# A change to a kernel

A Trainium2 kernel in raw Bass for eight cores. Each change is traced through the code before it is run; then its result is given, and at the end why.

## The inputs

From the reference program:

~~~python
D_MODEL = 1024
BATCH = 1
SEQ = 1024
DEPTH = 1
N_POOL_GROUPS = 4
POOL_WINDOWS = (2, 4, 8, 16)
D_POOL = D_MODEL // 2
POOL_GROUP_DIM = D_POOL // N_POOL_GROUPS
HEAD_DIM = 64
D_ATTN = D_MODEL - D_POOL
N_HEADS = D_ATTN // HEAD_DIM
D_MIX = D_POOL + D_ATTN
D_IN = D_POOL + 3 * D_ATTN
D_FF = ((8 * D_MODEL // 3 + 255) // 256) * 256
CONV_WIDTH = 3
Q_BLOCK = 128
N_MOD = 6
EPS = 1e-6
kernel_name = "hybrid_pool_stickbreaking_convffn_adaln"
_drawn_inputs = setup_inputs
def setup_inputs(seed: int = 0) -> dict:
    key = jax.random.key(seed)
    ks = jax.random.split(key, 20)
    f32 = jnp.float32
    n = lambda k, shape, s: jax.random.normal(k, shape, f32) * s
    return {
        "x": n(ks[0], (BATCH, SEQ, D_MODEL), 1.0),
        "c": n(ks[1], (BATCH, D_MODEL), 1.0),
        "ada_w": n(ks[2], (DEPTH, D_MODEL, N_MOD * D_MODEL), 0.5 * D_MODEL ** -0.5),
        "ada_b": n(ks[3], (DEPTH, N_MOD * D_MODEL), 0.02),
        "norm1_g": 1.0 + n(ks[4], (DEPTH, D_MODEL), 0.05),
        "w_in": n(ks[5], (DEPTH, D_MODEL, D_IN), D_MODEL ** -0.5),
        "pool_w": n(ks[6], (DEPTH, N_POOL_GROUPS, POOL_GROUP_DIM, POOL_GROUP_DIM), POOL_GROUP_DIM ** -0.5),
        "pool_b": n(ks[7], (DEPTH, N_POOL_GROUPS, POOL_GROUP_DIM), 0.02),
        "pool_scale": 1.0 + n(ks[8], (DEPTH, D_POOL), 0.1),
        "q_norm_g": 1.0 + n(ks[9], (DEPTH, HEAD_DIM), 0.05),
        "k_norm_g": 1.0 + n(ks[10], (DEPTH, HEAD_DIM), 0.05),
        "attn_out_g": 1.0 + n(ks[11], (DEPTH, N_HEADS, HEAD_DIM), 0.05),
        "w_out": n(ks[12], (DEPTH, D_MIX, D_MODEL), D_MIX ** -0.5),
        "norm2_g": 1.0 + n(ks[13], (DEPTH, D_MODEL), 0.05),
        "w_up": n(ks[14], (DEPTH, D_MODEL, 2 * D_FF), D_MODEL ** -0.5),
        "conv_w": n(ks[15], (DEPTH, CONV_WIDTH, 2 * D_FF), CONV_WIDTH ** -0.5),
        "conv_b": n(ks[16], (DEPTH, 2 * D_FF), 0.02),
        "w_down": n(ks[17], (DEPTH, D_FF, D_MODEL), D_FF ** -0.5),
    }
def setup_inputs(seed=0):
    import zlib
    import numpy as np
    out = dict(_drawn_inputs(seed))
    spreads = {}
    factors = {'norm1_g': 3.821,
     'pool_b': 8.0,
     'pool_scale': 3.098,
     'q_norm_g': 8.0,
     'k_norm_g': 8.0,
     'attn_out_g': 5.294,
     'norm2_g': 3.852,
     'conv_b': 8.0}
    for name, (base, spread) in spreads.items():
        noise = np.random.default_rng([zlib.crc32(name.encode()), seed]).standard_normal(out[name].shape)
        drawn = base * np.exp(spread * noise) if base else spread * noise
        out[name] = __import__('jax').numpy.asarray(drawn.astype(out[name].dtype))
    for name, factor in factors.items():
        out[name] = (out[name] * factor).astype(out[name].dtype)
    return out
~~~

## The kernel

This version passes the check below. Parts that the changes do not touch are left out, as marked.

~~~python
from contextlib import ExitStack
import numpy as np
import concourse.bass as bass
from concourse import mybir
F32 = mybir.dt.float32
F32R = mybir.dt.float32r
BF16 = mybir.dt.bfloat16
ALU = mybir.AluOpType
ACT = mybir.ActivationFunctionType
AXIS = mybir.AxisListType
P = 128
CORES = 8
# ... lines 13 to 17 left out
POOL_WINDOWS = (2, 4, 8, 16)
HEADS, HD = 8, 64
PAIRS = HEADS * HD // P
DFF = 2816
FT = DFF // P
NB = S // P
CONV_HALO = 2
HALO = 18
RUN = P // 2
HQ, SEG = RUN + CONV_HALO, RUN + HALO
Q, OWN = 2 * HQ, 2 * SEG
QOFF = HALO - CONV_HALO
EPS = 1e-6
MASKED = -1e30
CH = 1024
HALF = 512
STEPS = NB + 1
# ... lines 35 to 40 stand in the diff
SCALE1, SHIFT1, GATE1, SHIFT2, SCALE2, GATE2 = range(6)
ADA_ORDER = (1, 0, 2, 3, 4, 5)
QUARTERS, GATE2_STEPS = 4, 3
KEYS_FIRST, VALUES_FIRST = (1, 2, 3, 4, 0), 3
EARLY = len(KEYS_FIRST)
X_ORDER = (1, 2, 0, 3, 4, 5, 6, 7)
X_NTH = {b: n + 1 for n, b in enumerate(X_ORDER)}
K_NTH = {b: n + 1 for n, b in enumerate(KEYS_FIRST + (5, 6, 7))}
KBUFS = 5
XBUFS = 5
# ... lines 51 to 57 stand in the diff
SUMS_BESIDE = (19, 20)
SUMS_IN = tuple(tuple(range(a, b)) for a, b in ((21, 22), (22, 24), (24, 26), (26, 28), (28, 31), (31, 34), (34, 37), (37, 38), (38, 40)))
OUT_FIRST = 5
GATE2_IN = {6: 0, 9: 1, 12: 2, 15: 3}
FIRST = (("c", KT), ("ident", P))
HEAD = (("scale1_b", KT), ("n1", KT), ("q_g", 1), ("k_g", 1))
PAR = (("of_a", len(MIXED)), ("of_b", len(MIXED)), ("bias_a", len(MIXED)), ("bias_b", len(MIXED)), ("last_a", FIRST_IN),
       ("goes_on", FIRST_IN), ("valid", 1), ("ada_b", 5 * KT), ("n2", KT), ("pool_b", GROUPS), ("pool_s", GROUPS),
       ("out_g", PAIRS), ("conv_w", 3 * 2 * FT), ("conv_b", 2 * FT))
TAB = (("headavg", P), ("tri", P), ("keep", Q), ("invcnt", GROUPS * Q))
TAB2 = (("masks", MASKED_STEPS * HQ),)
def columns_of(fields):
    cols, end = {}, 0
    for name, n in fields:
        cols[name] = slice(end, end + n)
        end += n
    return cols, end
# ... lines 75 to 77 left out
TAB_COL, TAB_END = columns_of(TAB)
# ... lines 79 to 95 left out
OWN_SLOT = {("xr", 5): 1, ("xr", 6): 0, ("xr", 7): 1, ("ada", 38): 0, ("ada", 39): 1}
RING0 = 5
RING1 = 16
def hybrid_layer(nc, w, cb, head, xb, xr, xo, first, par, tab, tab2, g2b, pw, out):
    with ExitStack() as ctx:
        base = (nc.sbuf_base + 31) // 32 * 32
        top = [base]
        def at(name, shape, dt, off):
            return nc.alloc_sbuf_tensor_at(name, shape, dt, offset=off)
        def take(nbytes):
            off = top[0]
            top[0] = (off + nbytes + 31) // 32 * 32
            assert top[0] <= 229368, top[0]
            return off
        def new(name, shape, dt=F32):
            n = 4 if dt != BF16 else 2
            for d in shape[1:]:
# ... lines 113 to 118 stand in the diff
        mask_b = new("mask_b", [P, MASKED_STEPS, HQ], BF16)
        c_act, c_row, head_sb = new("c_act", [P, KT]), new("c_row", [P, D])[:, :], new("first_params", [P, HEAD_END])
        mod_sum = new("mod_sum", [P, 5 * KT])
        modc = new("modc", [P, 5 * KT])
        gain = new("gain", [P, 2 * KT])
        qk_gain = new("qk_gain", [P, 1])
        x_own = new("x_own", [P, KT, OWN])
        ring = [new(f"ring{j}", [P, CH]) for j in range(RING0)]
        kv_at = take(4 * KT * HALF * 4)
        wk_hi, wk_lo, wv_hi, wv_lo = (at(name, [P, KT, HALF], F32R, kv_at + KT * HALF * 4 * j)
                                      for j, name in enumerate(("wk_hi", "wk_lo", "wv_hi", "wv_lo")))
        ring += [at(f"ring{RING0 + j}", [P, CH], F32, kv_at + 4 * CH * j) for j in range(RING1)]
        x_at = take(2 * XBUFS * KT * P * 4)
        x_buf = lambda name, j, shape, dt, off=0: at(name, shape, dt, x_at + 4 * KT * P * j + off)
        x_hi = [x_buf(f"x_hi{b}", X_HOME[b][0], [P, KT, P], F32R) for b in range(NB)]
        x_lo = [x_buf(f"x_lo{b}", X_HOME[b][1], [P, KT, P], F32R) for b in range(NB)]
        x_raw = [x_buf(f"x_raw{b}", X_HOME[b][1], [P, CH], F32) for b in range(NB)]
        v_rows = [x_buf(f"v_rows{b}", XBUFS + b % 4, [P, HALF], F32, HALF * 4 * (b // 4)) for b in range(NB)]
        h_at = take(4 * KT * OWN)
        h_own, mix = at("h_own", [P, KT, OWN], F32, h_at), at("mix", [P, KT, Q], F32, h_at)
        sq, c_line = at("sq", [P, KT, OWN], F32, h_at), at("c_line", [1, D], F32, h_at)
        win_a = at("win_a", [P, GROUPS, OWN], F32, h_at)
        win_b = at("win_b", [P, GROUPS, OWN], F32, h_at + 4 * GROUPS * OWN)
        xss, rstd_x = new("xss", [P, NB]), new("rstd_x", [P, NB])
        shift_b = new("shift_b", [P, 2 * HALF])
        q_pad = new("q_pad", [P, 2, PAIRS, 2, HQ])
        k_at = take(KBUFS * HALF * 4)
        k_rows = [at(f"k_rows{j}", [P, HALF], F32, k_at + HALF * 4 * j) for j in range(KBUFS)]
        kn_at = take(2 * HALF * 4)
        kn = [at(f"kn{j}", [P, HALF], F32, kn_at + HALF * 4 * j) for j in range(2)]
        ksq = kn
        sq_sum = at("sq_sum", [P, OWN], F32, kn_at)
        kT_at = take(2 * HALF * 4)
        kT = [at(f"kT{j}", [P, HALF], F32, kT_at + HALF * 4 * j) for j in range(2)]
        ksum, krstd = new("ksum", [P, HEADS]), new("krstd", [P, HEADS])
        shift_sum = [at("shift_sum_k", [P, HALF], F32, k_at), at("shift_sum_v", [P, HALF], F32, kT_at + HALF * 4)]
        rstd_own = at("rstd_own", [P, OWN], F32, kT_at + HALF * 4)
        tab2_sb = at("tables2", [P, TAB2_END], F32, kn_at + HALF * 4)
        u_cols = new("u_cols", [P, GROUPS, OWN])
        z_at = take(KT * CH * 4)
# ... lines 159 to 164 stand in the diff
        kT_first = at("kT_first", [P, HALF], F32, z_at + HEADS * HQ * 4 * 12)
        v_first = at("v_first", [P, HALF], F32, z_at + HEADS * HQ * 4 * 13)
        ring += [at(f"w_key{j}", [P, CH], F32, z_at + 4 * CH * j) for j in range(KT // 2)]
        ring += [at(f"w_value{j}", [P, CH], F32, z_at + 4 * CH * (KT // 2 + j)) for j in range(KT // 2)]
        ring += [x_buf(f"w_u{g}", g, [P, CH], F32) for g in range(GROUPS)]
        ring += [at(f"rows{j}", [P, CH], F32, z_at + 4 * HEADS * Q * 4 + 4 * CH * j) for j in range(2)]
        qsq = at("qsq", [P, PAIRS * Q], F32, z_at)
        wpool, gate2_b = x_buf("wpool", 0, [P, GROUPS, P], F32), x_buf("gate2_b", 2, [P, D], F32)
        acc = [x_buf(f"gate2_acc{j}", 3, [P, 2, 256], F32, 2048 * j) for j in range(2)]
        osq = x_buf("osq", XBUFS + 4, [P, PAIRS * Q], F32)
        x2T, h2 = zbuf("x2T", 0), zbuf("h2", 1)
        sq2 = zbuf("sq2", 2)
        x2_rows = at("x2_rows", [P, D], F32, z_at + HEADS * Q * 4 * 3)
        out_rows = at("out_rows", [P, D], F32, z_at + HEADS * Q * 4 * 4)
        rstd2 = at("rstd2", [P, Q], F32, z_at + HEADS * Q * 4 * 5)
        wd_hi = [x_buf(f"wd_hi{n}", j, [P, D], F32R) for n, j in enumerate((0, 1, 4))]
        wd_lo = [x_buf(f"wd_lo{n}", XBUFS + j, [P, D], F32R) for n, j in enumerate((0, 1, 4))]
        ffn_at = z_at + HEADS * Q * 4 * 6
        ffn = lambda name, j, n=2, dt=F32: [at(f"{name}{i}", [P, P], dt, ffn_at + 4 * P * (j + i)) for i in range(n)]
        cgate, cval, silu, ff = ffn("cgate", 0), ffn("cval", 2), ffn("silu", 4), ffn("ff", 6)
        ff_hi, ff_lo = ffn("ff_hi", 8, 1 + DOWN_LAG, F32R), ffn("ff_lo", 9 + DOWN_LAG, 1 + DOWN_LAG, F32R)
        ps = ctx.enter_context(nc.psum_tensor("ps", [P, 8, 512], F32))
        KP, VP, KTB, Z0, O0 = 0, 1, 2, 3, 6
        def c_(name, a=0, b=None):
            t, sl = ((head_sb, HEAD_COL[name]) if name in HEAD_COL else (par_sb, PAR_COL[name]) if name in PAR_COL else
                     (tab_sb, TAB_COL[name]) if name in TAB_COL else (first_sb, FIRST_COL[name]))
# ... lines 191 to 193 left out
        ident, headavg, tri = c_("ident"), c_("headavg"), c_("tri")
        def sem(name):
            return ctx.enter_context(nc.semaphore(name))
        s_cb, s_first = sem("c_line_in"), sem("first_in")
        s_par, s_avg, s_tab, s_tab2 = sem("params_in"), sem("head_average_in"), sem("tables_in"), sem("copied_tables_in")
        s_xo, s_g2b, s_pw, s_out = (sem("x_own_in"), sem("gate2_bias_in"), sem("pool_weights_in"), sem("rows_stored"))
        s_ring = [sem(f"ring_in{j}") for j in range(len(ring))]
        s_fill, s_setup = sem("fills_done"), sem("constants_ready")
# ... lines 202 to 209 left out
        s_ownnorm, s_hown = sem("own_x_normed"), sem("h_own_ready")
        s_xin = [sem(f"x_in{b}") for b in range(NB)]
        s_xhi, s_xlo = sem("x_hi_ready"), sem("x_split")
        s_xsq, s_rstdln, s_rstdx = sem("row_squares_summed"), sem("row_rstd_half"), sem("row_rstd_ready")
        s_wkhi, s_wklo, s_wvhi, s_wvlo = (sem("wk_hi_ready"), sem("wk_split"), sem("wv_hi_ready"), sem("wv_split"))
        s_shk, s_shv = sem("shift_products_k_summed"), sem("shift_products_v_summed")
        s_shps, s_shb = sem("shift_row_in_psum"), sem("shift_row_ready")
        s_qk, s_used = sem("q_products"), sem("u_weights_used")
        s_qsq, s_qms, s_qrstd, s_qpad, s_ucols = (sem("q_squared"), sem("q_mean_squares"), sem("q_rstd"), sem("q_ready"),
                                                  sem("u_ready"))
        s_k, s_v, s_kev, s_vev = sem("k_in_psum"), sem("v_in_psum"), sem("k_rows_ready"), sem("v_rows_ready")
        s_kraw, s_vraw = sem("k_raw_out_of_psum"), sem("v_raw_out_of_psum")
        s_ksq, s_ksum, s_krstd, s_kn = sem("k_squared"), sem("k_square_sums"), sem("k_rstd"), sem("k_normed")
        s_kturn, s_kT = sem("k_turned"), sem("kT_ready")
        s_qmixa, s_qmix = sem("mixed_queries_of_run_a"), sem("mixed_queries_ready")
        s_kfirst, s_vfirst = sem("first_block_keys_added"), sem("first_block_values_added")
# ... lines 226 to 231 stand in the diff
        s_osq, s_oms, s_orstd, s_mixo = sem("o_squared"), sem("o_mean_squares"), sem("o_rstd"), sem("o_mix_ready")
        s_proj, s_x2, s_sq2, s_ms2, s_rstd2, s_h2a, s_h2 = (
            sem("out_proj_in_psum"), sem("x2_ready"), sem("x2_squared"), sem("x2_mean_squares"), sem("x2_rstd"),
            sem("h2_scaled"), sem("h2_ready"))
        s_xturn, s_xrows = sem("x2_turned"), sem("x2_rows_ready")
        s_gate, s_val = sem("gate_in_psum"), sem("val_in_psum")
        s_cbase, s_ctap, s_conv = sem("conv_base_ready"), sem("conv_tap_added"), sem("conv_ready")
        s_silu, s_ff, s_ffhi, s_fflo = sem("silu_ready"), sem("ff_ready"), sem("ff_hi_ready"), sem("ff_lo_ready")
        s_wdhi, s_wdlo, s_down = sem("wd_hi_ready"), sem("wd_split"), sem("down_used")
        s_fin, s_rows = sem("ffn_gated"), [sem(f"out_quarter{j}_ready") for j in range(QUARTERS)]
        s_dchain = sem("vector_chain")
        slot_of, fill_of, prev_in = {}, {}, {}
        kv_end = STREAM.index(("out", OUT_FIRST))
        W_SLOT = RING0 + RING1
        fills, holder, n_ring = [0] * len(ring), {}, 0
        for n, chunk in enumerate(STREAM):
# ... lines 248 to 284 left out
        def uc(g):
            return slice(UC * g, UC * g + UC)
        def zps(t, g):
            return ps[:, Z0 + (NU * t + g) % 3, 0:UC]
# ... lines 289 to 308 left out
        def residual(engine, j):
            cols = quarter(j)
            return engine.tensor_tensor(out_rows[:, cols], out_rows[:, cols], x2_rows[:, cols], ALU.add)
# ... lines 312 to 320 left out
        def _(sp):
# ... lines 322 to 324 left out
            for chunk in STREAM:
# ... lines 326 to 356 left out
                if chunk == ("ada", 13):
                    sp.dma_start(tab_sb[:, 0:2 * P], tab[:, 0:2 * P]).then_inc(s_avg, 16)
# ... lines 359 to 370 left out
        def _(pool):
# ... lines 372 to 380 left out
            def pooling():
                u, a, b = (w[:, :, :].rearrange("p g (r t) -> p g r t", r=2) for w in (u_cols, win_a, win_b))
                pool.wait_ge(s_ucols, 2)
                pool.wait_ge(s_loss, NU * 6)
# ... lines 385 to 388 left out
                chained(g_.tensor_tensor(a[:, :, :, 1:], u[:, :, :, 1:], u[:, :, :, 0:SEG - 1], ALU.add))
                chained(g_.tensor_tensor(b[:, 1:, :, 3:], a[:, 1:, :, 3:], a[:, 1:, :, 1:SEG - 2], ALU.add))
                chained(g_.tensor_tensor(a[:, 2:, :, 7:], b[:, 2:, :, 7:], b[:, 2:, :, 3:SEG - 4], ALU.add))
                chained(g_.tensor_tensor(b[:, 3, :, 15:], a[:, 3, :, 15:], a[:, 3, :, 7:SEG - 8], ALU.add))
                inv = c_("invcnt").rearrange("p (g r t) -> p g r t", g=GROUPS, r=2)
                for win, g0 in ((a, 0), (b, 1)):
                    chained(g_.tensor_tensor(win[:, g0::2, :, QOFF:], win[:, g0::2, :, QOFF:], inv[:, g0::2, :, :], ALU.mult))
                    g_.tensor_tensor(u[:, g0::2, :, QOFF:], win[:, g0::2, :, QOFF:], u[:, g0::2, :, QOFF:],
                                     ALU.subtract).then_inc(s_pooled, 1)
            def gate2_sums(j):
                a, summed = acc[j % 2], GATE2_STEPS * j
                both = flat(a[:, :, :])
                for half in range(2):
# ... lines 402 to 406 left out
                    if half == 0:
                        if j >= 2:
                            pool.wait_ge(s_val, gate2_tile[j - 2] + 1)
                        g_.tensor_tensor(both, two, raw(chunk)[:, 512:1024], ALU.add).then_inc(s_g2sum, 1)
                    else:
                        chained(g_.tensor_tensor(two, two, raw(chunk)[:, 512:1024], ALU.add))
                pool.wait_ge(s_g2sum, summed + 1)
                g_.tensor_tensor(both, both, two, ALU.add).then_inc(s_g2sum, 1)
                pool.wait_ge(s_g2sum, summed + 2)
                g_.tensor_tensor(a[:, 0, :], a[:, 0, :], a[:, 1, :], ALU.add).then_inc(s_g2sum, 1)
# ... lines 417 to 427 left out
        def _(act):
            a_ = nc.scalar
            act.preload_act_table_set("silu_and_others")
            for j, bank in enumerate((KTB, KP)):
                act.wait_ge(s_cps, j + 1)
                a_.activation(c_row[:, HALF * j:HALF * j + HALF], ps[:, bank, :], ACT.Silu).then_inc(s_crow, 1)
            act.preload_act_table_set("natural_log_exp_and_others")
            def wk_high(k):
                act.wait_ge(*arrived(("wk", k // 2)))
                act.wait_ge(s_gain, k + 1)
                a_.activation(wk_hi[:, k, :], half_of("wk", k), ACT.Identity, scale=gain[:, k:k + 1]).then_inc(s_wkhi, 1)
            def wv_high(k):
                act.wait_ge(*arrived(("wv", k // 2)))
                a_.activation(wv_hi[:, k, :], half_of("wv", k), ACT.Identity, scale=gain[:, k:k + 1]).then_inc(s_wvhi, 1)
            def x_high(b):
# ... lines 443 to 446 left out
                a_.activation(hi, src, ACT.Identity).then_inc(s_xhi, 1)
            def own_squares():
                act.wait_ge(s_xo, 16)
                a_.activation(sq[:, :, :], x_own[:, :, :], ACT.Square).then_inc(s_sq, 1)
            def own_rstd():
                act.wait_ge(s_ms, 1)
                a_.activation(rstd_own[:, :], ps[:, KTB, 0:OWN], ACT.Ln, bias=EPS, scale=1.0 / D).then_inc(s_msread, 1)
                act.wait_ge(s_msread, 1)
                a_.activation(rstd_own[:, :], rstd_own[:, :], ACT.Exp, scale=-0.5).then_inc(s_rstd, 1)
            def own_tile(k):
# ... lines 457 to 459 left out
                a_.activation(h_own[:, k, :], h_own[:, k, :], ACT.Identity, scale=gain[:, k:k + 1],
                              bias=modc[:, n:n + 1]).then_inc(s_hown, 1)
            def row_rstd(b):
                act.wait_ge(*arrived(("xr", b)))
                a_.activation(raw(("xr", b)), raw(("xr", b)), ACT.Square, accum_out=xss[:, b:b + 1]).then_inc(s_xsq, 1)
                act.wait_ge(s_xsq, b + 1)
                a_.activation(rstd_x[:, b:b + 1], xss[:, b:b + 1], ACT.Ln, bias=EPS, scale=1.0 / D).then_inc(s_rstdln, 1)
                act.wait_ge(s_rstdln, b + 1)
                a_.activation(rstd_x[:, b:b + 1], rstd_x[:, b:b + 1], ACT.Exp, scale=-0.5).then_inc(s_rstdx, 1)
            def shift_row(half):
                act.wait_ge(s_shps, half + 1)
                a_.activation(shift_b[:, HALF * half:HALF * half + HALF], ps[:, KTB, :], ACT.Identity).then_inc(s_shb, 1)
            def query_squares():
                act.wait_ge(s_qk, KT)
                for bank, n, lo in ((Z0, 3 * Q, 0), (Z0 + 1, Q, 3 * Q)):
                    a_.activation(qsq[:, lo:lo + n], ps[:, bank, 0:n], ACT.Square).then_inc(s_qsq, 1)
            def query_rstd():
                for j, (bank, n, lo) in enumerate(((Z0 + 2, 3 * Q, 0), (KTB, Q, 3 * Q))):
                    act.wait_ge(s_qms, j + 1)
                    a_.activation(qsq[:, lo:lo + n], ps[:, bank, 0:n], ACT.Ln, bias=EPS).then_inc(s_qrstd, 1)
                act.wait_ge(s_qrstd, 2)
                a_.activation(qsq[:, :], qsq[:, :], ACT.Exp, scale=-0.5).then_inc(s_qrstd, 1)
            def pooled_input(j, bank, a, b):
                act.wait_ge(s_used, (3, 4)[j])
                a_.activation(u_cols[:, a:b, :], ps[:, bank, 0:(b - a) * OWN].rearrange("p (g t) -> p g t", t=OWN),
                              ACT.Identity).then_inc(s_ucols, 1)
            def key_raw(b):
                act.wait_ge(s_k, K_NTH[b])
                a_.activation(k_rows[b][:, :], k_ps(b), ACT.Identity).then_inc(s_kraw, 1)
            def value_raw(b):
                act.wait_ge(s_v, b + 1)
                a_.activation(v_rows[b][:, :], v_ps(b), ACT.Identity).then_inc(s_vraw, 1)
            def key_squares(b):
                act.wait_ge(s_kev, b + 1)
                if b == 1:
                    act.wait_ge(s_setup, 4)
                if b >= 2:
                    act.wait_ge(s_kturn, b - 1)
                a_.activation(ksq[b % 2][:, :], k_rows[b % KBUFS][:, :], ACT.Square).then_inc(s_ksq, 1)
            def key_rstd(b):
# ... lines 500 to 502 left out
                a_.activation(krstd[:, :], ksum[:, :], ACT.Ln, bias=EPS, scale=1.0 / HD).then_inc(s_krstd, 1)
                act.wait_ge(s_krstd, 2 * b + 1)
                a_.activation(krstd[:, :], krstd[:, :], ACT.Exp, scale=-0.5).then_inc(s_krstd, 1)
            def key_cols(b):
                act.wait_ge(s_kturn, b + 1)
                if b >= 2:
                    act.wait_ge(s_z, NU * (b - 1))
                    act.wait_ge(s_kfirst, min(b - 1, FIRST_IN))
                a_.activation(kT[b % 2][:, :], ps[:, KTB, :], ACT.Identity).then_inc(s_kT, 1)
            def softlog(t):
                for g in range(NU):
                    act.wait_ge(s_z, NU * t + g + 1)
                    if t:
                        act.wait_ge(s_loss, NU * (t - 1) + g + 1)
                    a_.activation(soft[:, uc(g)], zps(t, g), ACT.Abs).then_inc(s_abs, 1)
                for g in range(NU + 1):
                    if g < NU:
                        act.wait_ge(s_abs, NU * t + g + 1)
                        a_.activation(soft[:, uc(g)], soft[:, uc(g)], ACT.Exp, scale=-1.0).then_inc(s_exp, 1)
                    if g:
                        act.wait_ge(s_exp, NU * t + g)
                        a_.activation(soft[:, uc(g - 1)], soft[:, uc(g - 1)], ACT.Ln, bias=1.0).then_inc(s_ln, 1)
            def weights(t):
                for g in range(NU):
                    act.wait_ge(s_e, NU * t + g + 1)
                    if t:
                        act.wait_ge(s_av, t)
                    for r in runs_of(t):
                        bias = 0.0
                        if t in MIXED:
                            n = MIXED.index(t)
                            bias = c_(("bias_a", "bias_b")[r], n, n + 1)
# ... lines 535 to 540 stand in the diff
                    act.wait_ge(s_e, NU * t + g + 1)
                    scale = c_("goes_on", t, t + 1) if t < FIRST_IN else 1.0
                    a_.activation(later_hi[:, uc(g)], later[:, uc(g)], ACT.Identity, scale=scale).then_inc(s_laterhi, 1)
            x_high(1)
            wk_high(0)
            x_high(2)
            wk_high(1)
            x_high(0)
            wk_high(2)
            x_high(3)
            wk_high(3)
            x_high(4)
            for k in range(4, KT):
                wk_high(k)
            own_squares()
            for k in range(6):
                wv_high(k)
# ... lines 558 to 567 left out
            for b in range(VALUES_FIRST):
                value_raw(b)
            shift_row(0)
            key_squares(0)
            key_rstd(0)
            value_raw(3)
            shift_row(1)
            key_squares(1)
            key_rstd(1)
            query_squares()
            query_rstd()
            key_cols(0)
            pooled_input(0, O0, 0, 3)
            for t in range(STEPS):
                softlog(t)
                if t == 0:
                    x_high(5)
# ... lines 585 to 590 stand in the diff
                    key_squares(t + 2)
                    key_rstd(t + 2)
                if t:
                    weights(t)
                else:
                    pooled_input(1, O0 + 1, 3, 4)
                if t + 1 < STEPS:
                    later_high(t)
                if t in (0, 1):
                    x_high(t + 6)
                if t < 3:
                    row_rstd(t + 5)
            act.wait_ge(s_av, STEPS)
            for j in range(2):
                a_.activation(osq[:, 2 * Q * j:2 * Q * j + 2 * Q], ps[:, O0 + j, 0:2 * Q], ACT.Square).then_inc(s_osq, 1)
            for j in range(2):
                act.wait_ge(s_oms, j + 1)
                sl = osq[:, 2 * Q * j:2 * Q * j + 2 * Q]
                a_.activation(sl, ps[:, Z0 + j, 0:2 * Q], ACT.Ln, bias=EPS).then_inc(s_orstd, 1)
                act.wait_ge(s_orstd, 2 * j + 1)
                a_.activation(sl, sl, ACT.Exp, scale=-0.5).then_inc(s_orstd, 1)
            for m in range(KT):
                act.wait_ge(s_x2, m + 1)
                a_.activation(sq2[:, Q * m:Q * m + Q], x2T[:, Q * m:Q * m + Q], ACT.Square).then_inc(s_sq2, 1)
            act.wait_ge(s_ms2, 1)
            a_.activation(rstd2[:, :], ps[:, Z0 + 2, 0:Q], ACT.Ln, bias=EPS, scale=1.0 / D).then_inc(s_rstd2, 1)
            act.wait_ge(s_rstd2, 1)
            a_.activation(rstd2[:, :], rstd2[:, :], ACT.Exp, scale=-0.5).then_inc(s_rstd2, 1)
            act.preload_act_table_set("silu_and_others")
            act.wait_ge(s_first, 16)
            a_.activation(c_act[:, :], c_("c"), ACT.Silu).then_inc(s_cact, 1)
            for j in range(2):
                act.wait_ge(s_xturn, j + 1)
                a_.activation(x2_rows[:, 512 * j:512 * j + 512], ps[:, O0 + j, :], ACT.Identity).then_inc(s_xrows, 1)
            def conv_base(f, half, src, dst, ready):
# ... lines 626 to 629 left out
                a_.activation(runs(dst[f % 2][:, :]), own_rows(src), ACT.Identity,
                              scale=c_("conv_w", 2 * 2 * FT + j, 2 * 2 * FT + j + 1),
                              bias=c_("conv_b", j, j + 1)).then_inc(s_cbase, 1)
            def ff_high(f):
# ... lines 634 to 636 left out
                a_.activation(ff_hi[f % (DOWN_LAG + 1)][:, :], ff[f % 2][:, :], ACT.Identity).then_inc(s_ffhi, 1)
            for f in range(FT):
# ... lines 639 to 644 left out
                a_.activation(wd_hi[f % (DOWN_LAG + 1)][:, :], raw(("down", f)), ACT.Identity).then_inc(s_wdhi, 1)
                act.wait_ge(s_conv, 2 * f + 1)
                a_.activation(silu[f % 2][:, :], cgate[f % 2][:, :], ACT.Silu).then_inc(s_silu, 1)
# ... lines 648 to 650 left out
        def _(dve):
# ... lines 652 to 657 left out
            def add_bias(which):
                a = KT * which
                return v_.tensor_tensor(modc[:, a:a + KT], mod_sum[:, a:a + KT], c_("ada_b", a, a + KT), ALU.add)
# ... lines 661 to 665 left out
            def gain_of(k):
                dve.wait_ge(s_adasum, k + 1)
                v_.tensor_scalar(gain[:, k:k + 1], mod_sum[:, k:k + 1], modc[:, k:k + 1], c_("n1", k, k + 1), ALU.add,
                                 ALU.mult).then_inc(s_gain, 1)
            def shift_of(k):
# ... lines 671 to 674 left out
                v_.tensor_scalar(modc[:, n:n + 1], mod_sum[:, n:n + 1], c_("ada_b", n, n + 1), None,
                                 ALU.add).then_inc(s_shift, 1)
            def wk_low(k):
                dve.wait_ge(s_wkhi, k + 1)
                v_.scalar_tensor_tensor(out=wk_lo[:, k, :], in0=half_of("wk", k), scalar=gain[:, k:k + 1],
                                        in1=wk_hi[:, k, :].bitcast(F32), op0=ALU.mult,
                                        op1=ALU.subtract).then_inc(s_wklo, 1)
            def wv_low(k):
                dve.wait_ge(s_wvhi, k + 1)
                v_.scalar_tensor_tensor(out=wv_lo[:, k, :], in0=half_of("wv", k), scalar=gain[:, k:k + 1],
                                        in1=wv_hi[:, k, :].bitcast(F32), op0=ALU.mult,
                                        op1=ALU.subtract).then_inc(s_wvlo, 1)
            def x_low(b):
                dve.wait_ge(s_xhi, X_NTH[b])
                src, hi, lo = x_cols(b)
                v_.tensor_tensor(lo, src, hi.bitcast(F32), ALU.subtract).then_inc(s_xlo, 1)
            def shift_product(kind, k):
# ... lines 692 to 696 left out
                else:
                    dve.wait_ge(done, k)
                    ins = v_.scalar_tensor_tensor(out=total[:, :], in0=half_of(kind, k), scalar=modc[:, n:n + 1],
                                                  in1=total[:, :], op0=ALU.mult, op1=ALU.add)
                ins.then_inc(done, 1)
            def normed_rows(dst, src, b, cols):
                return v_.scalar_tensor_tensor(out=dst, in0=src, scalar=rstd_x[:, b:b + 1], in1=shift_b[:, cols],
                                               op0=ALU.mult, op1=ALU.add)
# ... lines 705 to 727 left out
            def key_sums(b):
# ... lines 729 to 731 left out
                v_.tensor_reduce(ksum[:, :], ksq[b % 2][:, :].rearrange("p (h d) -> p h d", d=HD), AXIS.X,
                                 ALU.add).then_inc(s_ksum, 1)
# ... lines 734 to 738 left out
            def losses(t):
                for g in range(NU):
                    dve.wait_ge(s_ln, NU * t + g + 1)
                    if t:
                        dve.wait_ge(s_e, NU * (t - 1) + g + 1)
                    v_.scalar_tensor_tensor(out=loss[:, uc(g)], in0=zps(t, g), scalar=0.0, in1=soft[:, uc(g)],
                                            op0=ALU.max, op1=ALU.add).then_inc(s_loss, 1)
            def later_sums(t):
                for g in range(NU):
                    dve.wait_ge(s_loss, NU * t + g + 1)
                    if t == 0:
                        v_.tensor_copy(later[:, uc(g)], loss[:, uc(g)]).then_inc(s_later, 1)
                        continue
                    dve.wait_ge(s_laterlo, NU * (t - 1) + g + 1)
                    scale = c_("goes_on", t - 1, t) if t <= FIRST_IN else 1.0
                    v_.scalar_tensor_tensor(out=later[:, uc(g)], in0=later[:, uc(g)], scalar=scale, in1=loss[:, uc(g)],
                                            op0=ALU.mult, op1=ALU.add).then_inc(s_later, 1)
            def later_low(t):
                for g in range(NU):
                    dve.wait_ge(s_laterhi, NU * t + g + 1)
                    scale = c_("goes_on", t, t + 1) if t < FIRST_IN else 1.0
# ... lines 760 to 765 stand in the diff
                else:
                    dve.wait_ge(done, b)
                    ins = v_.scalar_tensor_tensor(out=total[:, :], in0=src[:, :], scalar=c_("last_a", b, b + 1), in1=total[:, :],
                                                  op0=ALU.mult, op1=ALU.add)
                ins.then_inc(done, 1)
            def pick_keys(b):
                dve.wait_ge(s_kT, b + 1)
                pick(kT_first, kT[b % 2], b, s_kfirst)
            def pick_values(b):
                dve.wait_ge(s_vev, b + 1)
                pick(v_first, v_rows[b], b, s_vfirst)
            def mixed_queries(n):
                q = q_mix[n][:, :, :, :].rearrange("p h m t -> p (h m) t")
                a, b = (q_pad[:, :, :, r, :].rearrange("p h m t -> p (h m) t") for r in range(2))
                v_.tensor_scalar(q, a, c_("of_a", n, n + 1), None, ALU.mult).then_inc(s_qmixa, 1)
                dve.wait_ge(s_qmixa, n + 1)
                v_.scalar_tensor_tensor(out=q, in0=b, scalar=c_("of_b", n, n + 1), in1=q, op0=ALU.mult,
                                        op1=ALU.add).then_inc(s_qmix, 1)
            def pool_maps():
                dve.wait_ge(s_y, 1)
                for g in range(GROUPS):
                    v_.tensor_scalar(mix[:, g, :], y_ps(g), c_("pool_b", g, g + 1), c_("pool_s", g, g + 1), ALU.add,
                                     ALU.mult).then_inc(s_mixp, 1)
            def gate2_quarter(j, f):
# ... lines 790 to 792 left out
                v_.tensor_tensor(gate2_b[:, cols], gate2_ps(f), gate2_b[:, cols], ALU.add).then_inc(s_g2, 1)
            def padded_queries():
                dve.wait_ge(s_qrstd, 3)
                dve.wait_ge(s_setup, 1)
# ... lines 797 to 808 left out
            chained(v_.tensor_scalar(modc[:, 0:KT], c_("scale1_b"), 1.0, None, ALU.add))
            v_.scalar_tensor_tensor(out=qk_gain[:, :], in0=c_("q_g"), scalar=HD ** -0.5, in1=c_("k_g"),
                                    op0=ALU.mult, op1=ALU.mult).then_inc(s_setup, 1)
# ... lines 812 to 835 left out
            v_.tensor_reduce(sq_sum[:, :], sq[:, :, :].rearrange("p k t -> p t k"), AXIS.X, ALU.add).then_inc(s_sqsum, 1)
# ... lines 837 to 839 left out
            for k in range(1, KT):
# ... lines 841 to 848 left out
                                     ALU.mult).then_inc(s_ownnorm, 1)
                if k == 4:
                    dve.wait_ge(s_fill, 2)
                    v_.tensor_scalar(negones[:, :], ones[:, :], -1.0, None, ALU.mult).then_inc(s_setup, 1)
                    dve.wait_ge(s_first, 16)
                    v_.tensor_copy(ident_b[:, :], ident).then_inc(s_setup, 1)
                if k == 5:
                    dve.wait_ge(s_tab2, 16)
                    v_.tensor_copy(flat(mask_b[:, :, :]), tab2_sb[:, TAB2_COL["masks"]]).then_inc(s_setup, 1)
            for k in range(3):
                shift_product("wv", k)
            key_rows(0)
            shift_product("wv", 3)
            key_sums(0)
            shift_product("wv", 4)
            key_norm(0)
            for k in range(5, KT):
# ... lines 866 to 871 stand in the diff
            key_rows(3)
            key_norm(1)
            for n in SUMS_BEFORE[1]:
                ada_sum(n)
            for b in range(2):
                value_rows(b)
            padded_queries()
            value_rows(2)
            dve.wait_ge(s_qpad, 4)
            for n in range(2):
                mixed_queries(n)
            key_rows(4)
            value_rows(3)
            for t in range(STEPS):
                if t:
                    later_low(t - 1)
                losses(t)
                if t == 8:
# ... lines 890 to 895 stand in the diff
                    for n in SUMS_BESIDE:
                        ada_sum(n)
                    value_rows(4)
                if t < 6:
                    key_sums(t + 2)
                if t in (2, 3, 4):
                    key_rows(t + 3)
                elif t in (5, 6, 7):
                    value_rows(t)
                if t < 6:
                    key_norm(t + 2)
                if t == 1:
                    dve.wait_ge(s_z, NU * MIXED[0] + NU)
                    mixed_queries(2)
                if t < FIRST_IN:
                    pick_keys(t)
                    pick_values(t)
# ... lines 913 to 919 left out
            v_.scalar_tensor_tensor(out=gain[:, KT:2 * KT], in0=modc[:, KT * SCALE2:KT * SCALE2 + KT], scalar=1.0,
                                    in1=c_("n2"), op0=ALU.add, op1=ALU.mult).then_inc(s_mod, 1)
# ... lines 922 to 927 left out
            for m in range(KT):
                dve.wait_ge(s_proj, min(3 * (m // 3) + 3, KT))
                v_.scalar_tensor_tensor(out=runs(x2T[:, Q * m:Q * m + Q]), in0=runs(proj_ps(m)),
                                        scalar=modc[:, KT * GATE1 + m:KT * GATE1 + m + 1], in1=taken(x_own[:, m, :]),
                                        op0=ALU.mult, op1=ALU.add).then_inc(s_x2, 1)
            def shifted(k):
# ... lines 934 to 936 left out
                v_.scalar_tensor_tensor(out=h2[:, sl], in0=h2[:, sl], scalar=modc[:, col:col + 1], in1=c_("keep"),
                                        op0=ALU.add, op1=ALU.mult).then_inc(s_h2, 1)
# ... lines 939 to 946 left out
            def taps(f, half, dst):
# ... lines 948 to 951 left out
                for j in (1, 0):
                    col = 2 * FT * j + FT * half + f
                    ins = v_.scalar_tensor_tensor(out=runs(d[:, :]), in0=runs(src)[:, :, j:j + RUN],
                                                  scalar=c_("conv_w", col, col + 1), in1=runs(d[:, :]), op0=ALU.mult, op1=ALU.add)
# ... lines 956 to 960 left out
            def ff_low(f):
# ... lines 962 to 965 left out
                v_.tensor_tensor(ff_lo[j][:, :], ff[f % 2][:, :], ff_hi[j][:, :].bitcast(F32),
                                 ALU.subtract).then_inc(s_fflo, 1)
            for f in range(FT):
# ... lines 969 to 973 left out
                v_.tensor_tensor(wd_lo[j][:, :], raw(("down", f)), wd_hi[j][:, :].bitcast(F32),
                                 ALU.subtract).then_inc(s_wdlo, 1)
# ... lines 976 to 998 left out
        def _(pe):
# ... lines 1000 to 1002 left out
            def add(dst, lhsT, rhs):
                return t_.matmul(dst, lhsT, rhs, start=False, stop=True, skip_group_check=True)
# ... lines 1005 to 1011 left out
            def column_tile(dst, chunk, moving):
                pe.wait_ge(*arrived(chunk))
                for k in range(KT):
                    mm = t_.matmul(dst, raw(chunk, k), moving(k), start=(k == 0), stop=(k == KT - 1))
                return mm
# ... lines 1017 to 1024 left out
            def keys(b, k):
# ... lines 1026 to 1030 left out
                mm = products(b, k, k_ps(b), wk_hi, wk_lo)
                if k == KT - 1:
                    mm.then_inc(s_k, 1)
            def values(b, k):
# ... lines 1035 to 1038 left out
                mm = products(b, k, v_ps(b), wv_hi, wv_lo)
                if k == KT - 1:
                    mm.then_inc(s_v, 1)
# ... lines 1042 to 1044 left out
            def queries(k):
                pe.wait_ge(s_hown, k + 1)
                pe.wait_ge(*arrived(("q", k // 2)))
                for m in range(PAIRS):
                    mm = add(ps[:, Z0 + m // 3, Q * (m % 3):Q * (m % 3) + Q], half_of("q", k)[:, P * m:P * m + P],
                             taken(h_own[:, k, :]))
                mm.then_inc(s_qk, 1)
# ... lines 1052 to 1055 left out
            def query_means():
                pe.wait_ge(s_avg, 16)
# ... lines 1058 to 1061 left out
            def turn_keys(b):
# ... lines 1063 to 1068 left out
                for p in range(PAIRS):
                    mm = t_.transpose(ps[:, KTB, P * p:P * p + P], kn[b % 2][:, P * p:P * p + P], ident)
                mm.then_inc(s_kturn, 1)
            def scores(t):
                if t == NB:
                    pe.wait_ge(s_kfirst, FIRST_IN)
                else:
                    pe.wait_ge(s_kT, t + 1)
                keys_of = kT_first if t == NB else kT[t % 2]
                if t in MIXED:
                    pe.wait_ge(s_qmix, MIXED.index(t) + 1)
                q = q_mix[MIXED.index(t)] if t in MIXED else q_pad[:, :, :, runs_of(t)[0], :]
                for g in range(NU):
                    if NU * t + g >= 3:
                        pe.wait_ge(s_attn, NU * t + g - 2)
                    for p in range(2 * g, 2 * g + 2):
                        mm = t_.matmul(zps(t, g)[:, Q * (p % 2):Q * (p % 2) + Q], keys_of[:, P * p:P * p + P], q[:, :, p, :],
                                       start=(p % 2 == 0), stop=True, skip_group_check=True)
                    if t < MASKED_STEPS:
                        mm = add(zps(t, g).rearrange("p (h t) -> p h t", t=HQ), ident_b[:, :], bc(mask_b[:, t, :], [P, UH, HQ], 1))
# ... lines 1089 to 1096 stand in the diff
                        mm = add(zps(t, g), negones[:, :], later_lo[:, uc(g)])
                    mm.then_inc(s_e, 1)
            def outputs(t):
                if t == NB:
                    pe.wait_ge(s_vfirst, FIRST_IN)
                else:
                    pe.wait_ge(s_vev, t + 1)
                pe.wait_ge(s_attn, NU * t + NU)
                v = v_first if t == NB else v_rows[t]
                a, b = runs_of(t)[0], runs_of(t)[-1] + 1
                for h in range(HEADS):
                    p, rows = h // 2, slice(HD * (h % 2), HD * (h % 2) + HD)
                    mm = add(ps[rows, O0 + p // 2, Q * (p % 2) + HQ * a:Q * (p % 2) + HQ * b], v[:, HD * h:HD * h + HD],
                             attn[:, h, a:b, :].rearrange("p r t -> p (r t)"))
                mm.then_inc(s_av, 1)
            def project(m, es):
                if 0 in es:
                    pe.wait_ge(*arrived(("out", m)))
                for e in es:
                    mm = add(proj_ps(m), raw(("out", m), e), mix[:, e, :])
                return mm
# ... lines 1118 to 1161 left out
            pe.wait_ge(s_setup, 4)
# ... lines 1163 to 1169 left out
            for t in range(1, STEPS):
# ... lines 1171 to 1178 left out
                if t < NB:
                    done, end = FILL_TO[t - 1][1] if t > 1 else 0, FILL_TO[t]
# ... lines 1181 to 1187 left out
            for g in range(GROUPS):
                mm = t_.matmul(y_ps(g), wpool[:, g, :], taken(u_cols[:, g, :]), start=True, stop=True)
            mm.then_inc(s_y, 1)
# ... lines 1191 to 1212 left out
            for m in range(KT):
                pe.wait_ge(s_sq2, m + 1)
                mm = t_.matmul(ps[:, Z0 + 2, 0:Q], ones[:, :], sq2[:, Q * m:Q * m + Q], start=(m == 0), stop=(m == KT - 1))
            mm.then_inc(s_ms2, 1)
            for m in range(KT):
                for r in range(2):
                    mm = t_.matmul(ps[RUN * r:RUN * r + RUN, O0 + m // 4, P * (m % 4):P * (m % 4) + P],
                                   x2T[:, Q * m + HQ * r + CONV_HALO:Q * m + HQ * r + HQ], ident, start=(m % 4 == 0),
                                   stop=True, skip_group_check=True)
                if m % 4 == 3:
                    mm.then_inc(s_xturn, 1)
            def up(f, half):
# ... lines 1225 to 1230 left out
                mm = column_tile(dst, chunk, lambda k: h2[:, Q * k:Q * k + Q])
                if half and f in GATE2_IN:
                    mm = gate2_rows(GATE2_IN[f], f)
                mm.then_inc(s_gate if half == 0 else s_val, 1)
            def down(f, halves=range(2)):
# ... lines 1236 to 1238 left out
                for h in halves:
                    for j, (a, b) in enumerate(parts):
# ... lines 1241 to 1243 left out
                        mm = t_.matmul(ps[:, KP + h, :], a[n][:, :], b[n][:, 512 * h:512 * h + 512],
                                       start=(f == 0 and j == 0), stop=(f == FT - 1 and j == 2))
                    if h or f == FT - 1:
                        mm.then_inc(s_down, 1)
            for kind in ("gate", "val"):
                pe.wait_ge(*arrived((kind, 0)))
            for k in range(KT):
                pe.wait_ge(s_h2, k + 1)
                for half, (kind, ready) in enumerate((("gate", s_gate), ("val", s_val))):
                    mm = t_.matmul(up_ps(0, half), raw((kind, 0), k), h2[:, Q * k:Q * k + Q], start=(k == 0),
                                   stop=(k == KT - 1))
                    if k == KT - 1:
                        mm.then_inc(ready, 1)
# ... lines 1257 to 1266 left out
def lay_out(i):
# ... lines 1268 to 1288 left out
    par, tab = (np.zeros((P, end), np.float32) for end in (PAR_END, TAB_END))
    fill = {
        "tri": np.where(r >= r.T, -1.0, 0.0), "headavg": (r // HD == r.T // HD) / float(HD),
# ... lines 1292 to 1295 left out
    for name, a in fill.items():
        dst, cols = (par, PAR_COL) if name in PAR_COL else (tab, TAB_COL)
# ... lines 1298 to 1305 left out
def core_arrays(n, xT, par, tab):
# ... lines 1307 to 1317 left out
    tab[:, TAB_COL["invcnt"]] = np.concatenate(inv).astype(np.float32)
    tab[:, TAB_COL["keep"]] = np.where(pos >= 0, 1.0, 0.0)
# ... lines 1320 to 1329 left out
def build_program(nc):
    n_w = sum(c[0] not in ROWS_IN for c in STREAM)
    shapes = {"w": (n_w, P, CH), "cb": (1, D), "head": (P, HEAD_END), "xb": (NB, P, CH), "xr": (NB, P, D), "xo": (P, KT, OWN),
              "first": (P, FIRST_END), "par": (P, PAR_END), "tab": (P, TAB_END), "tab2": (P, TAB2_END), "g2b": (P, D), "pw": (P, GROUPS, P)}
# ... lines 1334 to 1351 left out
~~~

## The check

Each version is built for the chip and then run in the instruction-level simulator with its race detector on. The run must end, and the outputs must be finite and agree with the reference within bounds. A version can fail by a data race, a semaphore race, a deadlock, NaN or inf, wrong values, a read of memory that it has not written, or a refusal by the build. The simulator fills memory that was never written with NaN and refuses most reads of bytes that still belong to an earlier tile.

## Change 1, to the kernel above

~~~diff
--- before.py
+++ after.py
@@ -35,6 +35,7 @@
 MIXED = (1, 2, 3)
 FIRST_IN = 4
 MASKED_STEPS = 6
+SPLIT = range(1, 7)
 UH = HEADS // 2
 UC = UH * HQ
 NU = 2
@@ -51,7 +52,7 @@
 X_HOME = {**{b: (b, XBUFS + b) for b in range(EARLY)}, 5: (0, 1), 6: (3, 2), 7: (4, XBUFS + 4)}
 UNITS = (("k", 5), ("k", 6), ("k", 7), ("v", 5), ("v", 6), ("v", 7))
 FILL = [(kind, b, k) for kind, b in UNITS for k in range(KT)]
-FILL_TO = {1: (4, 8), 2: (11, 15), 3: (19, 22), 4: (26, 29), 5: (33, 36), 6: (40, 44), 7: (48, 48)}
+FILL_TO = {1: (6, 8), 2: (13, 15), 3: (20, 22), 4: (27, 29), 5: (34, 36), 6: (41, 43), 7: (48, 48)}
 POOL_IN = 1
 DOWN_LAG = 2
 SUMS_BEFORE = ((16, 17), (18,))
@@ -113,6 +114,7 @@
                 n *= d
             return at(name, shape, dt, take(n))
         first_sb, par_sb, tab_sb = new("first", [P, FIRST_END]), new("params", [P, PAR_END]), new("tables", [P, TAB_END])
+        tri_r = at("tri_r", [P, P], F32R, top[0] - (4 * TAB_END + 31) // 32 * 32 + 4 * TAB_COL["tri"].start)
         ones = new("ones", [P, P])
         negones = new("negones", [P, P], F32R)
         zeros_b, ident_b = new("zeros_b", [P, 512], BF16), new("ident_b", [P, P], BF16)
@@ -159,6 +161,7 @@
         zbuf = lambda name, j, dt=F32: at(name, [P, HEADS * Q], dt, z_at + HEADS * Q * 4 * j)
         half_z = lambda name, j, dt=F32: at(name, [P, HEADS * HQ], dt, z_at + HEADS * HQ * 4 * j)
         soft, loss, later = half_z("soft", 0), half_z("loss", 1), half_z("later", 2)
+        loss_hi, loss_lo = half_z("loss_hi", 0, F32R), half_z("loss_lo", 1, F32R)
         attn = at("attn", [P, HEADS, 2, HQ], F32, z_at + HEADS * HQ * 4 * 4)
         later_hi, later_lo = half_z("later_hi", 6, F32R), half_z("later_lo", 7, F32R)
         q_mix = [at(f"q_mix{t}", [P, 2, PAIRS, HQ], F32, z_at + HEADS * HQ * 4 * j) for t, j in zip(MIXED, (3, 14, 3))]
@@ -226,6 +229,7 @@
         s_z, s_abs, s_exp, s_ln, s_loss = (sem("scores_ready"), sem("abs_ready"), sem("exp_ready"), sem("softlog_ready"),
                                            sem("loss_ready"))
         s_laterhi, s_laterlo = sem("later_hi_ready"), sem("later_lo_ready")
+        s_losshi, s_losslo = sem("loss_hi_ready"), sem("loss_lo_ready")
         s_later, s_e, s_attn, s_av = sem("later_ready"), sem("exponent_ready"), sem("attn_ready"), sem("attn_used")
         s_pool, s_pooled, s_y, s_mixp = (sem("pool_step"), sem("pooled_ready"), sem("pool_map_in_psum"),
                                          sem("pool_mix_ready"))
@@ -535,6 +539,10 @@
                         ins = a_.activation(attn[:, UH * g:UH * g + UH, r, :], zps(t, g).rearrange("p (h t) -> p h t", t=HQ), ACT.Exp,
                                             bias=bias)
                     ins.then_inc(s_attn, 1)
+            def loss_high(t):
+                for g in range(NU):
+                    act.wait_ge(s_loss, NU * t + g + 1)
+                    a_.activation(loss_hi[:, uc(g)], loss[:, uc(g)], ACT.Identity).then_inc(s_losshi, 1)
             def later_high(t):
                 for g in range(NU):
                     act.wait_ge(s_later, NU * t + g + 1)
@@ -585,6 +593,8 @@
                     value_raw(4)
                 if t + 1 < NB:
                     key_cols(t + 1)
+                if t in SPLIT:
+                    loss_high(t)
                 if t == 0:
                     weights(t)
                 if t < 6:
@@ -760,6 +770,11 @@
                     v_.scalar_tensor_tensor(out=later_lo[:, uc(g)], in0=later[:, uc(g)], scalar=scale,
                                             in1=later_hi[:, uc(g)].bitcast(F32), op0=ALU.mult,
                                             op1=ALU.subtract).then_inc(s_laterlo, 1)
+            def loss_low(t):
+                for g in range(NU):
+                    dve.wait_ge(s_losshi, NU * (t - SPLIT[0]) + g + 1)
+                    v_.tensor_tensor(loss_lo[:, uc(g)], loss[:, uc(g)], loss_hi[:, uc(g)].bitcast(F32),
+                                     ALU.subtract).then_inc(s_losslo, 1)
             def pick(total, src, b, done):
                 if b == 0:
                     ins = v_.tensor_scalar(total[:, :], src[:, :], c_("last_a", 0, 1), None, ALU.mult)
@@ -866,6 +881,8 @@
                 shift_product("wv", k)
             key_rows(1)
             key_rows(2)
+            dve.wait_ge(s_avg, 16)
+            v_.tensor_copy(tri_r[:, :], tri).then_inc(s_setup, 1)
             for n in SUMS_BEFORE[0]:
                 ada_sum(n)
             key_sums(1)
@@ -890,6 +907,8 @@
                     pool_maps()
                 if t + 1 < STEPS:
                     later_sums(t)
+                if t in SPLIT:
+                    loss_low(t)
                 if t < 3:
                     x_low(t + 5)
                 if t == 0:
@@ -1089,8 +1108,15 @@
                     mm.then_inc(s_z, 1)
             def exponents(t):
                 for g in range(NU):
-                    pe.wait_ge(s_loss, NU * t + g + 1)
-                    mm = add(zps(t, g), tri, loss[:, uc(g)])
+                    pe.wait_ge(s_setup, 5)
+                    if t in SPLIT:
+                        pe.wait_ge(s_losshi, NU * (t - SPLIT[0]) + g + 1)
+                        add(zps(t, g), tri_r[:, :], loss_hi[:, uc(g)])
+                        pe.wait_ge(s_losslo, NU * (t - SPLIT[0]) + g + 1)
+                        mm = add(zps(t, g), tri_r[:, :], loss_lo[:, uc(g)])
+                    else:
+                        pe.wait_ge(s_loss, NU * t + g + 1)
+                        mm = add(zps(t, g), tri_r[:, :].bitcast(F32), loss[:, uc(g)])
                     if t:
                         pe.wait_ge(s_laterlo, NU * (t - 1) + g + 1)
                         add(zps(t, g), negones[:, :], later_hi[:, uc(g)])
~~~

### Trace

1. Hunks in order.
 - `SPLIT = range(1, 7)`: steps 1 to 6.
 - `FILL_TO` moves its first ends to 6, 13, 20, 27, 34, 41, 48 and its second for steps 4 to 6.
 - `tri_r`: an F32R name inside the tables buffer.
 - `loss_hi`, `loss_lo`: F32R names at half_z slots 0 and 1.
 - Semaphores `s_losshi`, `s_losslo`.
 - `loss_high` on ScalarE, called after `key_cols(t + 1)`.
 - `loss_low` on VectorE, called after `later_sums(t)`.
 - `tri_r` copy, a fifth `s_setup` increment.
 - `exponents`: wait 5 on `s_setup`, then two F32R matmuls in split steps, otherwise `tri_r` bitcast to F32.

2. Does `tri_r` start on `tri`? It is created straight after `tab_sb`, so `top[0]` is the rounded end of the tables. Every `take` starts at a multiple of 32, so subtracting the rounded 4*TAB_END gives the start of `tab_sb`. `headavg` takes 128 columns, so `tri` starts 512 bytes in. The names match.

3. Who writes those bytes first? `sp.dma_start(tab_sb[:, 0:2 * P], tab[:, 0:2 * P]).then_inc(s_avg, 16)` carries both `headavg` and `tri`. The copy waits for `s_avg` 16. It reads and writes the same addresses element for element; the 2-port split of VectorE gives trouble for shifted overlap, and here the shift is zero. Values are 0 and -1, exact in F32R. Could the wait stall the ring? The DMA goes out at chunk ("ada", 13); the next VectorE work is the sums of chunks 16 and 17. The stream order itself is left out, but `query_means` also needs `s_avg`. No printed line makes a cycle.

4. `s_setup`: increments are qk_gain 1, negones 2, ident_b 3, mask 4, then tri_r 5, all VectorE in program order. Waits at 1 and 4 keep their meanings. The PE wait of 5 can only be met by the copy.

5. Does `loss_hi` overwrite `soft` too early? `loss_high(t)` waits `s_loss` at 2t+g+1, incremented by the instruction that reads `soft[:, uc(g)]`. For t=1, g=0 the value is 3; for t=6, g=1 it is 14. That instruction itself waited for `s_ln`, so ScalarE's write is finished as well. Closed for each g.

6. Does `softlog(t + 1)` overwrite `loss_hi` while PE reads it? Its first write waits for `s_z` and `s_loss`, of which `s_loss` does not cover that. On the same ScalarE queue, however, `weights(t)` comes first and waits `s_e` 2t+1 and 2t+2. `s_e` is attached to the last matmul of each half, and the Trainium skill on TensorE says matmuls complete in program order. So the matmuls on `loss_hi` and `loss_lo` are over. VectorE's read of `loss_hi` is covered through `s_losslo`, on which PE waits before the second matmul. Closed at t=1, t=6 and at the handover to t=7.

7. Does `loss_lo` overwrite `loss` under a reader? Readers at split t are `loss_high` (closed by `s_losshi`), `later_sums(t)` and `loss_low` itself. PE no longer reads `loss` under that name in these steps. `loss_low` is elementwise at equal addresses and both inputs start at partition 0. `later_sums(t)` is earlier on VectorE, with no semaphore between its read and the write. Is that write-after-read a hazard? The Trainium skill on PSUM states that the queue is strict FIFO, and on VectorE that a next op does not start until the pipe empties; the warning there concerns read-after-write and notes that un-held ops may start earlier. Here the earlier g=0 read of loss is separated from its overwrite by the g=1 op, while the g=1 read is separated by `loss_low` g=0. A later instruction's write is unlikely to come ahead of an earlier one's read in a FIFO stream. One point stays: `later_sums` itself waits on `s_laterlo`, which looks like a self wait over the same kind of pair, so a strict detector could object.

8. Next write of `loss`: `losses(t + 1)` waits `s_e` 2t+g+1, after the PE reads of `loss_lo`. At t=7 `SPLIT` has ended, `losses(7)` writes plain F32, and PE reads `loss` after `s_loss` 15. Closed.

9. Counts. `s_losshi` goes up twice per split step: t=1 waits 1 and 2, t=3 waits 5 and 6, t=6 waits 11 and 12; the total is 12. `s_losslo` is the same. At t=0 none is awaited.

10. Deadlock by the new edges. `exponents(t)` now needs `loss_high(t)`, behind `key_cols(t + 1)`, which needs `s_kturn` t+2, so `turn_keys(t + 1)`. That needs `key_norm(t + 1)`, issued on VectorE in step t-1: available. Its `s_kfirst` wait of min(t, 4) is met by `pick_keys(min(t, 4) - 1)`, in step t-1 at the latest. If PE issued `turn_keys(t + 1)` after `exponents(t)` there would be a cycle; the placement is in left-out lines, so no failure can be shown.

11. Fills. Step 6 now reaches unit 40, block 7 values k=0, in the first portion, where 40 previously ended it. If it must wait for `value_rows(6)`, that is VectorE step 6, behind `loss_low(6)`, hence `loss_high(6)`, `key_cols(7)` and `turn_keys(7)`. None of these needs `exponents(6)`. Block 6 values end at unit 39, before it. The other first ends cross no new block. Again only the unseen place of `turn_keys` could close a loop. Ends 6..8, 13..15 and on to 48 increase and reach all 48 units.

12. Operands and numbers. `tri_r` [128,128] and `loss_hi` [128,264] have the shape and type of `negones` and `later_hi`, written by ScalarE or VectorE as F32R. The output is the same PSUM half bank, accumulating with `start=False`. hi plus lo keeps nearly fp32 precision, and the weights are exact, so values hold.

13. Forecast: the riskiest new access is `loss_lo` on top of `loss`, closed by `s_losshi`, VectorE's FIFO order and `s_e`; next is `loss_hi` on `soft`, closed by `weights(t)` waiting for `s_e`. The residual risks are the unseen `turn_keys` position and a strict same-engine check. A pass is expected.

Verdict before the run: it passes the check (chance of passing: 77 in 100).

### Result

The version passed the check. It also gave the right result on a Trainium2 chip.

## Why change 1 passed

A near version read memory that it had not written, or went out of bounds:

~~~text
RuntimeError: Attempt to read data for sbuf tensor tables_51 (id: 8) accessed memory that's potentially conflicting with
  - tri_r_52 (line 105, 
~~~

From that version to this one:

~~~diff
--- before.py
+++ after.py
@@ -1109,6 +1109,6 @@
             def exponents(t):
                 for g in range(NU):
+                    pe.wait_ge(s_setup, 5)
                     if t in SPLIT:
-                        pe.wait_ge(s_setup, 5)
                         pe.wait_ge(s_losshi, NU * (t - SPLIT[0]) + g + 1)
                         add(zps(t, g), tri_r[:, :], loss_hi[:, uc(g)])
@@ -1117,5 +1117,5 @@
                     else:
                         pe.wait_ge(s_loss, NU * t + g + 1)
-                        mm = add(zps(t, g), tri, loss[:, uc(g)])
+                        mm = add(zps(t, g), tri_r[:, :].bitcast(F32), loss[:, uc(g)])
                     if t:
                         pe.wait_ge(s_laterlo, NU * (t - 1) + g + 1)
~~~

The weakest place is the second name over the table bytes. `tri_r` is allocated inside `tab_sb`, and `v_.tensor_copy(tri_r[:, :], tri)` rewrites the `tri` columns under the F32R name. From then on those bytes belong to `tri_r`. The deciding rule comes from the check and the message: most reads of bytes that now belong to another tile are refused.

Steps outside `SPLIT` (0, 7 and 8) still need the triangle in plain F32. This version reads it as `tri_r[:, :].bitcast(F32)`, through the owning name, after `pe.wait_ge(s_setup, 5)`, which the copy's fifth increment meets. The near version used `add(zps(t, g), tri, loss[:, uc(g)])` there, without that wait, and the message names `tables_51` read in conflict with `tri_r_52`. The likely first read is step 0, since the copy stands before the step loop on VectorE; the message does not name the instruction. `headavg` lies in other columns and keeps its owner.

The values 0 and -1 survive the F32R copy, so the near version's bytes would likely be the same on a chip; that was not run. The reuse of `soft` and `loss` passed too: `loss_high` waits for `s_loss`, `loss_low` for `s_losshi`, `losses(t + 1)` for `s_e`, and `softlog(t + 1)` follows `weights(t)`, which waits for `s_e`; none of these waits covers the read of `loss` by `later_sums(t)` ahead of `loss_low` (step 7).

The trace in hindsight. Steps 2 to 4 placed the alias, its writer and the fifth increment, but no step asked under which name the unsplit steps may read it. Step 13 named "`loss_lo` on top of `loss`" as riskiest, while the near run failed at `tri_r` over the tables.

Step 1, "its second for steps 4 to 6", is false: only step 6 changes its second end, from 44 to 43. Step 12, "`loss_hi` [128,264]", is false: the buffer is [128,528], and 264 columns are one `uc(g)` slice. Its "the same PSUM half bank" is loose as well: `zps(t, g)` takes 264 of the 512 columns of a bank, which is more than half.

The result settles the doubts about the unseen `turn_keys` place (steps 10, 11), the stream order (step 3) and the strict same-engine check (step 7). Steps 3, 10 and 11 rested on left-out lines.

To carry over. When a copy gives part of a buffer a new dtype name in place, check that every later read of those bytes, the unsplit branch included, goes through the new name and waits for the copy.
